# A change to a kernel

A Trainium2 kernel in raw Bass. Each change is traced through the code before it is run; then its result is given, and at the end why.

## The inputs

From the reference program:

~~~python
D_MODEL = 2048
BATCH = 1
SEQ = 512
DEPTH = 1
DEC_BATCH = 8
DEC_SEQ = 16
PAST_LEN = 256
CHUNK = 64
GLA_HEADS = 4
GLA_DK = D_MODEL // 2
GLA_DV = D_MODEL
GLA_DK_HEAD = GLA_DK // GLA_HEADS
GLA_DV_HEAD = GLA_DV // GLA_HEADS
GLA_GATE_RANK = 16
GLA_GATE_NORM = 16.0
CONV_CH = D_MODEL // 2
CONV_WIDTH = 31
PEER_HEADS = 8
PEER_NKEYS = 128
PEER_EXPERTS = PEER_NKEYS * PEER_NKEYS
PEER_DQ = 256
PEER_DQ_HALF = PEER_DQ // 2
PEER_TOPK = 16
PEER_BLOCK = 128
EPS = 1e-6
IN_WIDTHS = (GLA_DK, GLA_DK, GLA_DV, GLA_DV, GLA_GATE_RANK, 2 * CONV_CH, D_MODEL, D_MODEL)
D_IN = GLA_DK * 2 + GLA_DV * 2 + GLA_GATE_RANK + 2 * CONV_CH + 2 * D_MODEL
kernel_name = 'hybrid_gla_conformer_peer_stream_step'
_drawn_inputs = setup_inputs
def setup_inputs(seed: int = 0) -> dict:
    key = jax.random.key(seed)
    ks = jax.random.split(key, 32)
    D = D_MODEL
    L = DEPTH
    def nrm(k, shape, s):
        return jax.random.normal(k, shape, jnp.float32) * s
    return {
        'x_prompt': nrm(ks[0], (BATCH, SEQ, D), 1.0),
        'x_sample': nrm(ks[1], (DEC_BATCH, DEC_SEQ, D), 1.0),
        'state_gla': nrm(ks[2], (L, DEC_BATCH, GLA_HEADS, GLA_DK_HEAD, GLA_DV_HEAD), 0.1),
        'cache_conv': nrm(ks[3], (L, DEC_BATCH, CONV_WIDTH - 1, CONV_CH), 0.5),
        'c_prompt': nrm(ks[4], (BATCH, D), 1.0),
        'c_sample': nrm(ks[5], (DEC_BATCH, D), 1.0),
        'w_ada': nrm(ks[6], (L, D, 6 * D), 0.5 * D ** -0.5),
        'b_ada': nrm(ks[7], (L, 6 * D), 0.02),
        'g_pre_mix': 1.0 + nrm(ks[8], (L, D), 0.02),
        'g_post_mix': 1.0 + nrm(ks[9], (L, D), 0.02),
        'w_in': nrm(ks[10], (L, D, D_IN), D ** -0.5),
        'w_alpha_up': nrm(ks[11], (L, GLA_GATE_RANK, GLA_DK), GLA_GATE_RANK ** -0.5),
        'b_alpha': nrm(ks[12], (L, GLA_DK), 0.1),
        'g_gla_out': 1.0 + nrm(ks[13], (L, GLA_DV_HEAD), 0.02),
        'w_gla_o': nrm(ks[14], (L, GLA_DV, D), GLA_DV ** -0.5),
        'w_dw': nrm(ks[15], (L, CONV_WIDTH, CONV_CH), CONV_WIDTH ** -0.5),
        'b_dw': nrm(ks[16], (L, CONV_CH), 0.02),
        'g_conv_ln': 1.0 + nrm(ks[17], (L, CONV_CH), 0.02),
        'b_conv_ln': nrm(ks[18], (L, CONV_CH), 0.02),
        'w_conv_o': nrm(ks[19], (L, CONV_CH, D), CONV_CH ** -0.5),
        'w_out': nrm(ks[20], (L, D, D), D ** -0.5),
        'g_pre_ffn': 1.0 + nrm(ks[21], (L, D), 0.02),
        'g_post_ffn': 1.0 + nrm(ks[22], (L, D), 0.02),
        'w_pq': nrm(ks[23], (L, D, PEER_HEADS * PEER_DQ), D ** -0.5),
        'k_sub1': nrm(ks[24], (L, PEER_NKEYS, PEER_DQ_HALF), PEER_DQ_HALF ** -0.5),
        'k_sub2': nrm(ks[25], (L, PEER_NKEYS, PEER_DQ_HALF), PEER_DQ_HALF ** -0.5),
        'u_exp': nrm(ks[26], (L, PEER_EXPERTS, D), D ** -0.5),
        'v_exp': nrm(ks[27], (L, PEER_EXPERTS, D), 0.25),
    }
def setup_inputs(seed=0):
    import zlib
    import numpy as np
    out = dict(_drawn_inputs(seed))
    spreads = {}
    factors = {'g_gla_out': 2.719, 'b_conv_ln': 2.904, 'g_post_ffn': 8.0}
    for name, (base, spread) in spreads.items():
        noise = np.random.default_rng([zlib.crc32(name.encode()), seed]).standard_normal(out[name].shape)
        drawn = base * np.exp(spread * noise) if base else spread * noise
        out[name] = __import__('jax').numpy.asarray(drawn.astype(out[name].dtype))
    for name, factor in factors.items():
        out[name] = (out[name] * factor).astype(out[name].dtype)
    return out
~~~

## The kernel

This version passes the check below. Parts that the changes do not touch are left out, as marked.

~~~python
from contextlib import ExitStack, contextmanager
import numpy as np
import concourse.bass as bass
from concourse import mybir
F32 = mybir.dt.float32
F32R = mybir.dt.float32r
U32 = mybir.dt.uint32
ALU = mybir.AluOpType
ACT = mybir.ActivationFunctionType
AX = mybir.AxisListType
P = 128
D = 2048
NP_TOK = 512
STREAMS = 8
ST_TOK = 16
NTOK = NP_TOK + STREAMS * ST_TOK
TT = NTOK // P
TP = NP_TOK // P
KD = D // P
NSEQ = 1 + STREAMS
# ... lines 21 to 23 left out
DVH = 512
DK = HEADS * DKH
DV = HEADS * DVH
RANK = 16
CC = 1024
CT = CC // P
TAPS = 31
HIST = TAPS - 1
# ... lines 32 to 35 left out
EPS = 1e-6
GATE_NORM = 16.0
NCOL = 512
QK = 4
QPC = KD // QK
# ... lines 41 to 46 left out
K_ID, K_CUMP, K_RESTP, K_CUMS, K_RESTS, K_ONES, K_IOTA = (P * n for n in range(7))
K_INDP = 7 * P
K_INDS = K_INDP + 2
# ... lines 50 to 52 left out
DN = ND * P
GT = tuple(range(ND, TT))
UNIT = 1024
# ... lines 56 to 68 left out
    spread = np.zeros((NSEQ, NTOK), np.float32)
# ... lines 70 to 75 left out
        self.eng, self.sem, self.base, self.n = eng, sem, 0, 0
    def mark(self, ins):
        ins.then_inc(self.sem, 1)
        self.n += 1
        return ins
    def sync(self, back=0):
        self.eng.wait_ge(self.sem, self.base + (self.n - back))
    def enter(self, i, per):
        self.outer, self.before = (self.base, self.n), self.base + self.n
        self.base, self.n, self.per = i * per + self.before, 0, per
    def leave_step(self):
        assert self.n == self.per, (self.n, self.per)
    def leave(self, steps):
        self.base, self.n = self.before + steps * self.per, 0
# ... lines 90 to 93 left out
def _build(nc, a, stack):
    stage_sems = []
    def sem(name):
        stage_sems.append(nc.alloc_semaphore(name))
        return stage_sems[-1]
    @contextmanager
    def stage():
        before = len(stage_sems)
        with ExitStack() as st, nc.Block() as block:
            yield st, block
        nc.clear_and_free_semaphores(stage_sems[before:])
        del stage_sems[before:]
        nc.all_engine_barrier()
    def dram(name, shape, dt=F32):
        return nc.dram_tensor(name, shape, dt).ap()
# ... lines 109 to 114 stand in the diff
    d_u = dram("d_u", (NTOK, CC))
    d_o = dram("d_o", (NTOK, DV))
    d_mb, d_m, d_mix = (dram(n, (NTOK, D)) for n in ("d_mb", "d_m", "d_mix"))
    d_x2, d_h2, d_q = (dram(n, (NTOK, D)) for n in ("d_x2", "d_h2", "d_q"))
# ... lines 119 to 125 stand in the diff
    half = 4 * TT * KD * P
    act_hi = nc.alloc_sbuf_tensor_at("act_hi", [P, TT, KD, P], F32R, offset=area)
    act_lo = nc.alloc_sbuf_tensor_at("act_lo", [P, TT, KD, P], F32R, offset=area + half)
# ... lines 129 to 132 left out
    ps = stack.enter_context(nc.psum_tensor("ps", [P, 8, NCOL], F32))
    ident = kc[:, K_ID:K_ID + P]
# ... lines 135 to 138 left out
    acc_done = sem("acc_done")
    bank_free = sem("bank_free")
# ... lines 141 to 143 left out
    t_taken = sem("t_taken")
    t_hi = sem("t_hi")
    store_gate = sem("store_gate")
    links = {}
    def link(eng, name):
        if name not in links:
            links[name] = Link(eng, {"act": l_act, "dve": l_dve, "pool": l_pool}[name])
        links[name].eng = eng
        return links[name]
    def load_quarter(sp, c, q, src):
        sp.wait_ge(w_split, c * QPC + (q + 1))
        sp.dma_start(w_in_st[:, q], src).then_inc(w_landed[q], 16)
    def split_hi(act, c, q, sums):
        act.wait_ge(w_landed[q], c * 16 + 16)
        if q == 1:
            act.wait_ge(acc_done, sums)
        else:
            act.wait_ge(w_used, c * (QPC - 1) + max(q, 1))
        act.activation(w_hi[:, q % 2], w_in_st[:, q], ACT.Copy).then_inc(w_hi_done, 1)
    def split_lo(dve, c, q):
        dve.wait_ge(w_hi_done, c * QPC + (q + 1))
        dve.tensor_tensor(w_lo[:, q % 2], w_in_st[:, q], w_hi[:, q % 2].bitcast(F32),
                          ALU.subtract).then_inc(w_split, 1)
# ... lines 167 to 170 left out
    def multiply_chunk(pe, c, g, quarters=QPC, q0=0, between=None):
# ... lines 172 to 188 left out
    def rows(w, col, q):
        return w[q * QK * P:(q + 1) * QK * P, bass.ds(col, NCOL)].rearrange("(k p) n -> p k n", p=P)
    NA = 6 * D // NCOL
# ... lines 192 to 194 left out
    with stage() as (st, block):
# ... lines 196 to 199 left out
        mod = sb(st, "mod", [NSEQ, 6 * D])
        g9 = sb(st, "n1_g9", [NSEQ, D])
        mod_t = sb(st, "mod_t", [P, 2, KD, 10])
        nss = sb(st, "n1_ss", [P, 4, TT])
        s_c, s_b, s_csplit, s_modout = sem("s_c"), sem("s_b"), sem("s_csplit"), sem("s_modout")
        s_csig, mod_read = sem("s_csig"), sem("mod_read")
        s_g9, x_in = sem("n1_g9"), [sem(f"n1_x{t}") for t in range(TT)]
        x_squared, x_var, x_std, x_rstd, x_scaled = (
# ... lines 208 to 215 stand in the diff
        def _(sp):
            sp.dma_start(c_in[:], a["cT"]).then_inc(s_c, 16)
            for c in range(NA):
                for q in range(QPC):
                    load_quarter(sp, c, q, a["w_ada"][c * QPC + q])
            for q in range(QPC):
                load_quarter(sp, NA, q, rows(a["w_in"], C_Q, q))
        @block.gpsimd
        def _(pool):
            pool.dma_start(kc[:], a["consts"]).then_inc(s_const, 16)
            pool.dma_start(mod[:], a["b_ada"].broadcast_to([NSEQ, 6 * D])).then_inc(s_b, 16)
            for t in range(TT):
# ... lines 228 to 233 stand in the diff
                rows_k = x_t[:, TP, k].rearrange("p (j n) -> p j n", j=STREAMS)
                by_stream = [mod_t[:, m, k, 1:NSEQ].unsqueeze(2).broadcast_to([P, STREAMS, ST_TOK]) for m in range(2)]
# ... lines 236 to 244 stand in the diff
            act.wait_ge(s_c, 16)
            act.activation(c_sig[:], c_in[:], ACT.Sigmoid).then_inc(s_csig, 1)
# ... lines 247 to 274 left out
            for c in range(NA):
                for q in range(QPC):
                    split_hi(act, c, q, c + 1)
                extras(c)
            split_hi(act, NA, 0, 0)
# ... lines 280 to 285 stand in the diff
            lk.mark(dve.tensor_tensor(c_in[:], c_in[:], c_sig[:], ALU.mult))
            lk.sync()
            lk.mark(dve.tensor_copy(c_hi[:, :, 0:NSEQ], c_in[:]))
# ... lines 289 to 296 left out
            def extras(c):
# ... lines 298 to 303 left out
                if c == MT - 1:
                    dve.wait_ge(s_g9, 16)
                    dve.wait_ge(mod_read, 8)
                    dve.scalar_tensor_tensor(out=mod[:, D:2 * D], in0=mod[:, D:2 * D], scalar=1.0, in1=g9[:],
                                             op0=ALU.add, op1=ALU.mult).then_inc(gain_done, 1)
                if c == MT + 1:
                    dve.wait_ge(mt_ready, 1)
# ... lines 311 to 316 stand in the diff
            split_lo(dve, 0, 0)
            for c in range(NA):
                for q in range(1, QPC):
# ... lines 320 to 324 left out
        def _(pe):
# ... lines 326 to 330 left out
            for c in range(NA):
# ... lines 332 to 352 left out
                if c == MT:
                    pe.wait_ge(gain_done, 1)
                    for m in range(2 * KD):
# ... lines 356 to 361 stand in the diff
    t_count = [0]
    def transpose_group(pe, G, g, src):
        pe.wait_ge(t_taken, G + 1)
        for j in range(4):
            mm = pe.transpose(ps[:, 4 + g, j * P:(j + 1) * P], src[:, j * P:(j + 1) * P], ident)
        mm.then_inc(t_ready, 1)
    def take_hi(act, G, g, t):
        act.wait_ge(t_ready, G + 1)
        act.activation(act_hi[:, bass.ds(t, 1), 4 * g:4 * g + 4].rearrange("p o j n -> p (o j n)"),
                       ps[:, 4 + g], ACT.Copy).then_inc(t_hi, 1)
    def take_lo(dve, G, g, t):
        dve.wait_ge(t_hi, G + 1)
        dve.tensor_tensor(act_lo[:, bass.ds(t, 1), 4 * g:4 * g + 4].rearrange("p o j n -> p (o j n)"),
# ... lines 375 to 512 stand in the diff
    c_v0 = c_q0 + 2 * NHALF
    c_u0 = c_v0 + DV // NCOL
# ... lines 515 to 522 left out
    at = np.cumsum([0, NTOK, HIST + NP_TOK, STREAMS * (HIST + ST_TOK), NP_TOK, NTOK - NP_TOK, TAPS + 1]).tolist()
# ... lines 524 to 536 left out
        ob = sb(st, "ob", [P, TT, NCOL])
# ... lines 538 to 544 left out
        ob_free, kout_free = sem("ob_free"), sem("kout_free")
        s_ob = [sem(f"s_ob{t}") for t in range(TT)]
# ... lines 547 to 675 left out
        def take(act, g, outs, func, dst=None):
# ... lines 677 to 847 left out
        ob = sb(st, "ob4", [P, TT, NCOL])
        mean, rstd = xw[:, 0:NTOK], xw[:, NTOK:2 * NTOK]
        sq = xw[:, 2 * NTOK:4 * NTOK].rearrange("p (a n) -> p a n", a=2)
        s_lnp, s_sum, s_mean, s_cent, s_sq, s_var = (sem("c4_" + n) for n in ("lnp", "sum", "mean", "cent", "sq", "var"))
        s_std, s_norm, s_silu, s_yhi, s_ylo, s_vs = (sem("c4_" + n) for n in ("std", "norm", "silu", "yhi", "ylo", "vs"))
        ob_free, s_gate = sem("c4_obfree"), sem("c4_gate")
        s_ob = [sem(f"c4_ob{t}") for t in range(TT)]
        s_cache = sem("s_cache")
        @block.sync
        def _(sp):
            sp.dma_start(lnp[:], a["lnp"]).then_inc(s_lnp, 16)
            with sp.Fori(0, N_CV) as i:
                for q in range(QPC):
                    load_quarter(sp, i + c_cv0, q, rows(a["w_conv_o"], i * (2 * NCOL) + q // 2 * NCOL, q % 2))
# ... lines 862 to 976 left out
    with stage() as (st, block):
        NS = 3
# ... lines 979 to 989 left out
        sq = sb(st, "sq", [P, DVH])
        ss = sb(st, "ss3", [P, TT, 4])
# ... lines 992 to 995 left out
        s_zero = sem("s_zero")
# ... lines 997 to 1173 left out
        def _(dve):
# ... lines 1175 to 1198 left out
            with dve.Fori(0, HEADS) as h:
                lk.enter(h, NU + TT)
                dve.wait_ge(s_dec, h * 16 + 16)
                for t in range(TT):
# ... lines 1203 to 1216 left out
                    dve.scalar_tensor_tensor(out=o_sb[:, t % NS], in0=ps[:, 2 + t % 2], scalar=ss[:, t, 3:4],
                                             in1=rt[:, t % NS], op0=ALU.mult, op1=ALU.mult).then_inc(post_done, 1)
                    if t == TP:
                        for j in range(STREAMS):
# ... lines 1221 to 1227 stand in the diff
            ob = sb(st, name + "_ob", [P, TT, NCOL])
            s_x = [sem(f"{name}_x{g}") for g in range(4)]
            ob_free, s_gate = sem(name + "_obfree"), sem(name + "_gate")
            s_ob = [sem(f"{name}_ob{t}") for t in range(TT)]
# ... lines 1232 to 1235 left out
            def _(sp):
                for q in range(QPC):
                    load_quarter(sp, c0, q, rows(weight, 0, q))
                if src is not None:
                    with sp.Fori(0, TT) as t:
                        for g in range(4):
                            sp.wait_ge(t_taken, t * 4 + (G0 + g + 1))
                            sp.dma_start(xt[:, g], src[bass.ds(t * P, P), g * NCOL:(g + 1) * NCOL]).then_inc(s_x[g], 16)
# ... lines 1244 to 1249 stand in the diff
                with pool.Fori(0, n_ch) as i:
                    for t in range(TT):
                        pool.wait_ge(bank_free, (i + g0) * TT + (TT + t + 1))
                        pool.sem_inc(store_gate, 1)
                        pool.dma_start(dst[t * P:(t + 1) * P, bass.ds(i * NCOL, NCOL)], ob[:, t]).then_inc(s_ob[t], 16)
                    for t in range(TT):
                        pool.wait_ge(s_ob[t], i * 16 + 16)
                        pool.sem_inc(ob_free, 1)
            @block.tensor
            def _(pe):
                if src is not None:
                    with pe.Fori(0, TT) as t:
                        for g in range(4):
                            pe.wait_ge(s_x[g], t * 16 + 16)
                            transpose_group(pe, t * 4 + (G0 + g), g, xt[:, g])
                    pe.wait_ge(t_taken, G0 + 4 * TT + 4)
                with pe.Fori(0, n_ch) as i:
                    multiply_chunk(pe, i + c0, i + g0)
            @block.scalar
            def _(act):
# ... lines 1270 to 1276 left out
                def step(i, last):
                    for q in range(1, QPC):
                        split_hi(act, i + c0, q, (i + g0) * TT + acc_base)
                        if q == 1 and gated:
                            act.wait_ge(bank_free, (i + g0) * TT + TT)
                            for t in range(TT):
# ... lines 1283 to 1289 stand in the diff
                            act.wait_ge(acc_done, (i + g0) * TT + (acc_base + t + 1))
                            act.wait_ge(ob_free, i * TT + (t + 1))
                            act.activation(ob[:, t], ps[:, t], ACT.Copy).then_inc(bank_free, 1)
# ... lines 1293 to 1296 left out
            def _(dve):
                lk = link(dve, "dve")
                split_lo(dve, c0, 0)
                if src is not None:
                    with dve.Fori(0, TT) as t:
                        for g in range(4):
                            take_lo(dve, t * 4 + (G0 + g), g, t)
# ... lines 1304 to 1310 stand in the diff
                        for t in range(TT):
                            dve.wait_ge(acc_done, (i + g0) * TT + (acc_base + t + 1))
                            dve.wait_ge(ob_free, i * TT + (t + 1))
# ... lines 1314 to 1316 left out
                with dve.Fori(0, n_ch - 1) as i:
# ... lines 1318 to 1320 left out
                    if gated:
                        lk.leave_step()
# ... lines 1323 to 1337 stand in the diff
    put_all = sb(stack, "put_all", [P, TT * SLOTS], U32)
    lk = link(None, "dve")
    route(nc, a, stage, sem, sb, kc, ps, (idx_all, wt_all, put_all), d_q, d_mod, d_post, d_wT, lk)
# ... lines 1341 to 1346 left out
def route(nc, a, stage, sem, sb, kc, ps, route_sb, d_q, d_mod, d_post, d_wT, lk):
    idx_all, wt_all, put_all = route_sb
    ident = kc[:, K_ID:K_ID + P]
    NH = 2 * PH
    with stage() as (st, block):
# ... lines 1352 to 1368 left out
        s_q, s_keys, q_turned, q_taken = sem("r_q"), sem("r_keys"), sem("r_turned"), sem("r_taken")
        q_free = sem("r_qfree")
# ... lines 1371 to 1381 stand in the diff
            pool.wait_ge(s_clear, 16 * NZ)
            pool.wait_ge(route_done, 1)
            for s in range(SLOTS):
                if s % TOPK == 0 and s > 0:
                    pool.wait_ge(s_put, 16 * s)
                put_weights(pool, d_wT, put_all, wt_all, s, s_put)
            pool.wait_ge(s_put, 16 * SLOTS)
# ... lines 1389 to 1406 stand in the diff
            with pe.Fori(0, TT) as t:
                pe.wait_ge(s_q, t * 16 + 16)
# ... lines 1409 to 1439 left out
        def _(dve):
            lk.eng = dve
# ... lines 1442 to 1449 stand in the diff
            def top16(n, values, best, where):
                for r in range(2):
                    eight = slice(8 * r, 8 * r + 8)
# ... lines 1453 to 1517 left out
def experts(nc, a, stage, sem, sb, ps, route_sb, act_hi, act_lo, area, d_post, d_wT, d_g, d_x2, d_h2):
    idx_all, wt_all, put_all = route_sb
    half = 4 * TT * KD * P
    spare = 4 * ND * KD * P
    NG = len(GT)
    NS = NG * SLOTS
# ... lines 1524 to 1547 left out
        ss = sb(st, "x_ss", [P, TT, 4])
# ... lines 1549 to 1559 left out
        s_put = sem("x_put")
        x_in = [sem(f"x_x{t}") for t in range(TT)]
        p_in = [sem(f"x_p{g}") for g in range(2)]
        s_ss, s_ms, s_sd, s_rs, s_f, y_done, s_y = (sem("x_" + n) for n in ("ss", "ms", "sd", "rs", "f", "y", "out"))
# ... lines 1564 to 1802 left out
    k, spread = constants()
# ... lines 1804 to 1850 left out
~~~

## The check

Each version is built for the chip and then run in the instruction-level simulator with its race detector on. The run must end, and the outputs must be finite and agree with the reference within bounds. A version can fail by a data race, a semaphore race, a deadlock, NaN or inf, wrong values, a read of memory that it has not written, or a refusal by the build. The simulator fills memory that was never written with NaN and refuses most reads of bytes that still belong to an earlier tile. The race detector takes semaphore waits and drains, with what follows from them, as order. Queue order serves between TensorE's matmuls and transposes, except in the row-tile case below; on another engine it does not order a compute instruction's write after an earlier compute instruction's read, whatever the distance. It also counts as data races, when nothing orders them, two engines on one PSUM bank and 32-partition quadrant, reads included; two matmuls from different row tiles of one tiling mode into one bank and quadrant; and two Pool instructions in which different Q7 cores both read or both write the same 16 partitions, the cores being counted from each operand's start partition. A wait on an engine's compute instruction covers its earlier compute instructions. Most reads of SBUF or PSUM bytes last written under another tensor's name are refused, padding included.

## Change 1, to the kernel above

~~~diff
--- before.py
+++ after.py
@@ -109,6 +109,7 @@
     def sb(st, name, shape, dt=F32):
         return st.enter_context(nc.sbuf_tensor(name, shape, dt))
     d_mod = dram("d_mod", (NSEQ, 6 * D))
+    d_mod2t = dram("d_mod2t", (P, 2 * KD * 10))
     d_qin, d_kin, d_kout = (dram(n, (NTOK, DK)) for n in ("d_qin", "d_kin", "d_kout"))
     d_v, d_r = dram("d_v", (NTOK, DV)), dram("d_r", (NTOK, DV))
     d_gates = dram("d_gates", (NTOK, 2 * D))
@@ -119,7 +120,7 @@
     d_decay = dram("d_decay", (P, DK // P, 2 * TP + STREAMS))
     d_wT = dram("d_wT", (NKEY, P, DN))
     d_g = dram("d_g", (NKEY, P, DN))
-    d_post = dram("d_post", (NSEQ, D))
+    d_post = d_mod[:, 5 * D:6 * D]
     kc = sb(stack, "kc", [P, K_END])
     area = -(-nc.sbuf_base // 32) * 32
     sb(stack, "act_area", [P, 2 * TT * KD * P])
@@ -208,8 +209,9 @@
             sem("n1_" + n) for n in ("squared", "var", "std", "rstd", "scaled"))
         xt_ready, xt_taken = sem("n1_turned"), sem("n1_taken")
         gain_done, mt_ready, mt_taken = sem("n1_gain"), sem("n1_mtready"), sem("n1_mttaken")
+        m2_ready, m2_taken, m2_clear = sem("n2_mtready"), sem("n2_mttaken"), sem("n2_mtclear")
         h_prompt, h_sample, h_hi = sem("n1_prompt"), sem("n1_sample"), sem("n1_hi")
-        SCALE0, TURN0, MT, AFF0 = 7, 8, 10, 14
+        SCALE0, TURN0, MT, AFF0, POST1, SCALE2 = 7, 8, 10, 14, 12, 20
         def affine_ks(c):
             return range(2 * (c - AFF0), 2 * (c - AFF0) + 2) if AFF0 <= c < AFF0 + KD // 2 else ()
         @block.sync
@@ -228,6 +230,8 @@
                 pool.dma_start(x_rows[:, t], a["x"][t * P:(t + 1) * P, :]).then_inc(x_in[t], 16)
             pool.dma_start(g9[:], a["g_pre_mix"].broadcast_to([NSEQ, D])).then_inc(s_g9, 16)
             pool.wait_ge(s_const, 16)
+            pool.wait_ge(gain_done, 1)
+            pool.dma_start(g9[:], a["g_post_mix"].broadcast_to([NSEQ, D])).then_inc(s_g9, 16)
             pool.wait_ge(mt_taken, 1)
             pool.wait_ge(xt_taken, GROUPS)
             for k in range(KD):
@@ -236,9 +240,14 @@
                 pool.tensor_tensor(rows_k, rows_k, by_stream[1], ALU.mult).then_inc(h_sample, 1)
                 pool.wait_ge(h_sample, 2 * k + 1)
                 pool.tensor_tensor(rows_k, rows_k, by_stream[0], ALU.add).then_inc(h_sample, 1)
-            pool.wait_ge(mod_read, NA)
+            for n, name in ((1, "g_pre_ffn"), (2, "g_post_ffn")):
+                pool.wait_ge(gain_done, n + 1)
+                pool.dma_start(g9[:], a[name].broadcast_to([NSEQ, D])).then_inc(s_g9, 16)
+            pool.wait_ge(m2_taken, 1)
+            pool.dma_start(d_mod2t, mod_t[:].rearrange("p m k s -> p (m k s)")).then_inc(s_modout, 16)
+            pool.wait_ge(gain_done, 4)
             pool.dma_start(d_mod, mod[:]).then_inc(s_modout, 16)
-            pool.wait_ge(s_modout, 16)
+            pool.wait_ge(s_modout, 32)
         @block.scalar
         def _(act):
             act.sem_inc(w_split, QPC)
@@ -280,6 +289,7 @@
         @block.vector
         def _(dve):
             lk = link(dve, "dve")
+            dve.memset(ps[:, 3, 0:2 * KD * 10], 0.0).then_inc(m2_clear, 1)
             lk.mark(dve.memset(c_hi[:].bitcast(F32), 0.0))
             lk.mark(dve.memset(c_lo[:].bitcast(F32), 0.0))
             dve.wait_ge(s_csig, 1)
@@ -311,6 +321,22 @@
                     dve.tensor_copy(mod_t[:].rearrange("p m k s -> p (m k) s")[:, :, 0:NSEQ],
                                     ps[:, 2, 0:2 * KD * 10].rearrange("p (m s) -> p m s", s=10)[:, :, 0:NSEQ]
                                     ).then_inc(mt_taken, 1)
+                if c == POST1 or c == NA - 1:
+                    n, at = (1, 2 * D) if c == POST1 else (3, 5 * D)
+                    dve.wait_ge(s_g9, 16 * (n + 1))
+                    dve.wait_ge(mod_read, c + 1)
+                    dve.tensor_tensor(mod[:, at:at + D], mod[:, at:at + D], g9[:], ALU.mult).then_inc(gain_done, 1)
+                if c == SCALE2:
+                    dve.wait_ge(s_g9, 48)
+                    dve.wait_ge(mod_read, c + 1)
+                    dve.scalar_tensor_tensor(out=mod[:, 4 * D:5 * D], in0=mod[:, 4 * D:5 * D], scalar=1.0, in1=g9[:],
+                                             op0=ALU.add, op1=ALU.mult).then_inc(gain_done, 1)
+                if c == NA - 1:
+                    dve.wait_ge(m2_ready, 1)
+                    dve.wait_ge(h_prompt, KD)
+                    dve.wait_ge(h_sample, 2 * KD)
+                    dve.tensor_copy(mod_t[:].rearrange("p m k s -> p (m k s)"), ps[:, 3, 0:2 * KD * 10]
+                                    ).then_inc(m2_taken, 1)
                 for k in affine_ks(c - 1):
                     dve.wait_ge(h_hi, k + 1)
                     dve.tensor_tensor(act_lo[:, :, k], x_t[:, :, k], act_hi[:, :, k].bitcast(F32), ALU.subtract)
@@ -356,6 +382,13 @@
                         mm = pe.transpose(ps[:, 2, 10 * m:10 * m + NSEQ], mod[:, m * P:(m + 1) * P],
                                           kc[0:NSEQ, K_ID:K_ID + NSEQ])
                     mm.then_inc(mt_ready, 1)
+                if c == SCALE2 + 1:
+                    pe.wait_ge(gain_done, 3)
+                    pe.wait_ge(m2_clear, 1)
+                    for m in range(2 * KD):
+                        mm = pe.transpose(ps[:, 3, 10 * m:10 * m + NSEQ], mod[:, 3 * D + m * P:3 * D + (m + 1) * P],
+                                          kc[0:NSEQ, K_ID:K_ID + NSEQ])
+                    mm.then_inc(m2_ready, 1)
     chunks = NA
     sums = 0
     acc_base = 1 + NA
@@ -375,138 +408,6 @@
                           ps[:, 4 + g],
                           act_hi[:, bass.ds(t, 1), 4 * g:4 * g + 4].rearrange("p o j n -> p (o j n)").bitcast(F32),
                           ALU.subtract).then_inc(t_taken, 1)
-    def norm_stage(name, src, col_shift, col_scale, g_row, G0, credit, residual=None):
-        with stage() as (st, block):
-            xt = sb(st, name + "_x", [P, D])
-            ht = sb(st, name + "_h", [P, D])
-            gain = sb(st, name + "_gain", [NSEQ, D])
-            shift = sb(st, name + "_shift", [NSEQ, D])
-            g9 = ht[0:NSEQ]
-            rowsel = sb(st, name + "_rowsel", [NSEQ, P])
-            ss = sb(st, name + "_ss", [P, 8])
-            if residual is not None:
-                post = sb(st, name + "_post", [NSEQ, D])
-                xr = sb(st, name + "_xr", [P, D])
-                gp = xt[0:NSEQ]
-                s_xr, s_mss, s_mvar, s_mstd, s_x2, s_kept, xr_free = (
-                    sem(name + n) for n in ("_xr", "_mss", "_mvar", "_mstd", "_x2", "_kept", "_xrfree"))
-            s_mod, s_x = sem(name + "_mod"), sem(name + "_x")
-            s_gain, s_ss, s_var, s_std = (sem(name + n) for n in ("_gain", "_ss", "_var", "_std"))
-            e_ready = sem(name + "_eready")
-            h_ready = sem(name + "_hready")
-            n_e = 8 if residual is None else 12
-            @block.sync
-            def _(sp):
-                sp.dma_start(gain[:], d_mod[:, col_scale:col_scale + D]).then_inc(s_mod, 16)
-                sp.dma_start(shift[:], d_mod[:, col_shift:col_shift + D]).then_inc(s_mod, 16)
-                sp.dma_start(g9, g_row.broadcast_to([NSEQ, D])).then_inc(s_mod, 16)
-                if residual is not None:
-                    sp.dma_start(post[:], d_mod[:, 2 * D:3 * D]).then_inc(s_mod, 16)
-                    sp.dma_start(gp, a["g_post_mix"].broadcast_to([NSEQ, D])).then_inc(s_mod, 16)
-                    sp.wait_ge(s_gain, 2)
-                with sp.Fori(0, TT) as t:
-                    if residual is None:
-                        sp.wait_ge(h_ready, t * 4 + 2)
-                    else:
-                        sp.wait_ge(xr_free, t + 1)
-                        sp.dma_start(xr[:], residual[bass.ds(t * P, P), :]).then_inc(s_xr, 16)
-                    sp.dma_start(xt[:], src[bass.ds(t * P, P), :]).then_inc(s_x, 16)
-                    sp.dma_start(rowsel[:], a["spread"][:, bass.ds(t * P, P)]).then_inc(s_x, 16)
-            @block.scalar
-            def _(act):
-                if credit:
-                    act.sem_inc(t_taken, 4)
-                act.sem_inc(h_ready, 2)
-                act.wait_ge(s_gain, 1 if residual is None else 2)
-                with act.Fori(0, TT) as t:
-                    act.wait_ge(s_x, t * 32 + 32)
-                    act.wait_ge(t_taken, t * 4 + (G0 + 4))
-                    if residual is not None:
-                        act.wait_ge(xr_free, t + 1)
-                        act.activation(ht[:], xt[:], ACT.Square, accum_out=ss[:, 4:5]).then_inc(s_mss, 1)
-                        act.wait_ge(s_mvar, t + 1)
-                        act.activation(ss[:, 6:7], ss[:, 5:6], ACT.Sqrt).then_inc(s_mstd, 1)
-                        act.wait_ge(s_x2, t * 4 + 4)
-                    act.activation(ht[:], xt[:], ACT.Square, accum_out=ss[:, 0:1]).then_inc(s_ss, 1)
-                    act.wait_ge(s_var, t + 1)
-                    act.activation(ss[:, 2:3], ss[:, 1:2], ACT.Sqrt).then_inc(s_std, 1)
-                    for g in range(4):
-                        take_hi(act, t * 4 + (G0 + g), g, t)
-            @block.vector
-            def _(dve):
-                lk = link(dve, "dve")
-                dve.wait_ge(s_mod, 48 if residual is None else 80)
-                dve.scalar_tensor_tensor(out=gain[:], in0=gain[:], scalar=1.0, in1=g9,
-                                         op0=ALU.add, op1=ALU.mult).then_inc(s_gain, 1)
-                if residual is not None:
-                    dve.tensor_tensor(post[:], post[:], gp, ALU.mult).then_inc(s_gain, 1)
-                with dve.Fori(0, TT) as t:
-                    lk.enter(t, 5 + (5 if residual is not None else 0))
-                    if residual is not None:
-                        dve.wait_ge(s_mss, t + 1)
-                        dve.tensor_scalar(ss[:, 5:6], ss[:, 4:5], 1.0 / D, EPS, ALU.mult, ALU.add).then_inc(s_mvar, 1)
-                        dve.wait_ge(s_mstd, t + 1)
-                        lk.mark(dve.reciprocal(ss[:, 7:8], ss[:, 6:7]))
-                        lk.sync()
-                        dve.wait_ge(s_xr, t * 16 + 16)
-                        for g in range(4):
-                            cols = slice(g * NCOL, (g + 1) * NCOL)
-                            dve.wait_ge(e_ready, t * n_e + (g + 1))
-                            lk.mark(dve.scalar_tensor_tensor(out=xt[:, cols], in0=xt[:, cols], scalar=ss[:, 7:8],
-                                                             in1=ps[:, g % 4], op0=ALU.mult, op1=ALU.mult))
-                            lk.sync()
-                            dve.tensor_tensor(xt[:, cols], xt[:, cols], xr[:, cols], ALU.add).then_inc(s_x2, 1)
-                        dve.wait_ge(s_x2, t * 4 + 4)
-                    dve.wait_ge(s_ss, t + 1)
-                    dve.tensor_scalar(ss[:, 1:2], ss[:, 0:1], 1.0 / D, EPS, ALU.mult, ALU.add).then_inc(s_var, 1)
-                    dve.wait_ge(s_std, t + 1)
-                    lk.mark(dve.reciprocal(ss[:, 3:4], ss[:, 2:3]))
-                    lk.sync()
-                    for g in range(4):
-                        cols = slice(g * NCOL, (g + 1) * NCOL)
-                        dve.wait_ge(e_ready, t * n_e + (n_e - 8 + 2 * g + 1))
-                        lk.mark(dve.scalar_tensor_tensor(out=ht[:, cols], in0=xt[:, cols], scalar=ss[:, 3:4],
-                                                         in1=ps[:, g % 2], op0=ALU.mult, op1=ALU.mult))
-                        dve.wait_ge(e_ready, t * n_e + (n_e - 8 + 2 * g + 2))
-                        lk.sync()
-                        dve.tensor_tensor(ht[:, cols], ht[:, cols], ps[:, 2 + g % 2], ALU.add).then_inc(h_ready, 1)
-                        if g > 0:
-                            take_lo(dve, t * 4 + (G0 + g - 1), g - 1, t)
-                    take_lo(dve, t * 4 + (G0 + 3), 3, t)
-                    lk.leave_step()
-                lk.leave(TT)
-            if residual is not None:
-                @block.gpsimd
-                def _(pool):
-                    pool.sem_inc(xr_free, 1)
-                    with pool.Fori(0, TT) as t:
-                        pool.wait_ge(s_x2, t * 4 + 4)
-                        pool.sem_inc(store_gate, 1)
-                        pool.dma_start(d_x2[bass.ds(t * P, P), :], xt[:]).then_inc(s_kept, 16)
-                        pool.wait_ge(h_ready, t * 4 + 6)
-                        pool.sem_inc(store_gate, 1)
-                        pool.dma_start(d_h2[bass.ds(t * P, P), :], ht[:]).then_inc(s_kept, 16)
-                        pool.wait_ge(s_kept, t * 32 + 32)
-                        pool.sem_inc(xr_free, 1)
-            @block.tensor
-            def _(pe):
-                pe.wait_ge(s_gain, 1 if residual is None else 2)
-                with pe.Fori(0, TT) as t:
-                    pe.wait_ge(s_x, t * 32 + 32)
-                    if residual is not None:
-                        pe.wait_ge(h_ready, t * 4 + 2)
-                        for g in range(4):
-                            pe.matmul(ps[:, g], rowsel[:], post[:, g * NCOL:(g + 1) * NCOL], start=True,
-                                      stop=True).then_inc(e_ready, 1)
-                        pe.wait_ge(s_x2, t * 4 + 4)
-                    for g in range(4):
-                        cols = slice(g * NCOL, (g + 1) * NCOL)
-                        pe.wait_ge(h_ready, t * 4 + (g + 1))
-                        pe.matmul(ps[:, g % 2], rowsel[:], gain[:, cols], start=True, stop=True).then_inc(e_ready, 1)
-                        pe.matmul(ps[:, 2 + g % 2], rowsel[:], shift[:, cols], start=True, stop=True).then_inc(e_ready, 1)
-                    for g in range(4):
-                        pe.wait_ge(h_ready, t * 4 + (g + 3))
-                        transpose_group(pe, t * 4 + (G0 + g), g, ht[:, g * NCOL:(g + 1) * NCOL])
     t_groups = 0
     NHALF = DK // NCOL
     c_q0 = NA
@@ -1221,7 +1122,7 @@
                             update(h, NCI + j)
                 lk.leave_step()
             lk.leave(HEADS)
-    def project_stage(name, weight, dst, c0, g0, src=None, G0=0, gated=False, credit=False):
+    def project_stage(name, weight, dst, c0, g0, src=None, G0=0, gated=False, credit=False, then=None):
         n_ch = D // NCOL
         with stage() as (st, block):
             xt = sb(st, name + "_x", [P, 4, NCOL])
@@ -1244,6 +1145,9 @@
                 with sp.Fori(1, n_ch) as i:
                     for q in range(QPC):
                         load_quarter(sp, i + c0, q, rows(weight, i * NCOL, q))
+                if then is not None:
+                    for q in range(QPC):
+                        load_quarter(sp, c0 + n_ch, q, rows(then, 0, q))
             @block.gpsimd
             def _(pool):
                 pool.sem_inc(ob_free, TT)
@@ -1283,7 +1187,7 @@
                                 tile = (slice(t * P, (t + 1) * P), bass.ds(i * NCOL, NCOL))
                                 act.dma_start(gt[:, t], d_gates[tile]).then_inc(s_gate, 16)
                                 act.dma_start(mt[:, t], d_mb[tile]).then_inc(s_gate, 16)
-                    if not last:
+                    if not last or then is not None:
                         split_hi(act, i + (c0 + 1), 0, acc_base)
                     if not gated:
                         for t in range(TT):
@@ -1304,7 +1208,7 @@
                 def step(i, last):
                     for q in range(1, QPC):
                         split_lo(dve, i + c0, q)
-                    if not last:
+                    if not last or then is not None:
                         split_lo(dve, i + (c0 + 1), 0)
                     if gated:
                         dve.wait_ge(s_gate, i * (32 * TT) + 32 * TT)
@@ -1323,15 +1227,242 @@
                 if gated:
                     lk.leave(n_ch - 1)
                 step(n_ch - 1, True)
+    def mid_stage(c_m, g_m, c_p, g_p, G0):
+        n_ch = D // NCOL
+        room = -(-nc.sbuf_base // 32) * 32
+        rows2 = nc.alloc_sbuf_tensor_at("n2_rows", [P, TT, D], F32, offset=area)
+        turned2 = nc.alloc_sbuf_tensor_at("n2_turned", [P, TT, KD, P], F32, offset=area + half)
+        with stage() as (st, block):
+            room = -(-nc.sbuf_base // 32) * 32
+            sb(st, "mid_room", [P, 6 * NCOL])
+            xt = nc.alloc_sbuf_tensor_at("mid_x", [P, 4, NCOL], F32, offset=room)
+            xres = nc.alloc_sbuf_tensor_at("mid_res", [P, D], F32, offset=room)
+            postc = nc.alloc_sbuf_tensor_at("mid_post", [P, 2, NCOL], F32, offset=room + 16 * NCOL)
+            ob = nc.alloc_sbuf_tensor_at("mid_ob", [P, TT, NCOL], F32, offset=room)
+            x2 = sb(st, "mid_x2", [P, TT, D])
+            m2t = sb(st, "mid_m2t", [P, 2, KD, 10])
+            grow = x2[:, 0]
+            sqs = sb(st, "mid_sqs", [P, TT, n_ch])
+            ns = sb(st, "mid_ns", [P, 8, TT])
+            s_x = [sem(f"mid_x{g}") for g in range(4)]
+            s_m2t, post_in, mo_sq, mo_out = sem("mid_m2t"), sem("mid_postin"), sem("mid_mosq"), sem("mid_moout")
+            v1_sum, v1_var, v1_std, v1_rstd = (sem("mid_1" + n) for n in ("sum", "var", "std", "rstd"))
+            x_in, x2_done = sem("mid_xin"), sem("mid_x2done")
+            v2_sq, v2_var, v2_std, v2_rstd = (sem("mid_2" + n) for n in ("sq", "var", "std", "rstd"))
+            scaled, nt_ready, nt_taken = sem("mid_scaled"), sem("mid_ntready"), sem("mid_nttaken")
+            h_prompt, h_sample, h_hi, h_lo = (sem("mid_h" + n) for n in ("prompt", "sample", "hi", "lo"))
+            x2_kept, rows_in, rows_used, row_h, h_kept = (
+                sem("mid_" + n) for n in ("x2kept", "rowsin", "rowsused", "rowh", "hkept"))
+            ob_free, s_ob = sem("mid_obfree"), [sem(f"mid_ob{t}") for t in range(TT)]
+            def last_mo(t):
+                return (g_m + n_ch - 1) * TT + acc_base + t + 1
+            @block.sync
+            def _(sp):
+                for t in range(TT):
+                    for g in range(4):
+                        sp.wait_ge(t_taken, t * 4 + (G0 + g + 1))
+                        sp.dma_start(xt[:, g], d_m[t * P:(t + 1) * P, g * NCOL:(g + 1) * NCOL]).then_inc(s_x[g], 16)
+                    if t == 0:
+                        sp.dma_start(m2t[:].rearrange("p m k s -> p (m k s)"), d_mod2t).then_inc(s_m2t, 16)
+                for i in range(n_ch):
+                    if i > 0:
+                        for q in range(QPC):
+                            load_quarter(sp, c_m + i, q, rows(a["w_out"], i * NCOL, q))
+                        sp.wait_ge(mo_out, i * TT)
+                    at = slice(2 * D + i * NCOL, 2 * D + (i + 1) * NCOL)
+                    sp.dma_start(postc[:, 0], d_mod[0:1, at].broadcast_to([P, NCOL])).then_inc(post_in, 16)
+                    for j in range(STREAMS):
+                        sp.dma_start(postc[j * ST_TOK:(j + 1) * ST_TOK, 1],
+                                     d_mod[1 + j:2 + j, at].broadcast_to([ST_TOK, NCOL])).then_inc(post_in, 16)
+                sp.wait_ge(t_taken, G0 + 4 * TT + 4)
+                sp.dma_start(xres[:], a["x"][0:P, :]).then_inc(x_in, 16)
+                for q in range(QPC):
+                    load_quarter(sp, c_p, q, rows(a["w_pq"], 0, q))
+                for t in range(1, TT):
+                    sp.wait_ge(x2_done, t)
+                    sp.dma_start(xres[:], a["x"][t * P:(t + 1) * P, :]).then_inc(x_in, 16)
+                for i in range(1, n_ch):
+                    for q in range(QPC):
+                        load_quarter(sp, c_p + i, q, rows(a["w_pq"], i * NCOL, q))
+            @block.gpsimd
+            def _(pool):
+                for t in range(TT):
+                    pool.wait_ge(x2_done, t + 1)
+                    pool.dma_start(d_x2[t * P:(t + 1) * P, :], x2[:, t]).then_inc(x2_kept, 16)
+                pool.wait_ge(s_m2t, 16)
+                pool.wait_ge(nt_taken, 4 * TT)
+                for k in range(KD):
+                    rows_k = turned2[:, TP, k].rearrange("p (j n) -> p j n", j=STREAMS)
+                    by_stream = [m2t[:, m, k, 1:NSEQ].unsqueeze(2).broadcast_to([P, STREAMS, ST_TOK]) for m in range(2)]
+                    pool.tensor_tensor(rows_k, rows_k, by_stream[1], ALU.mult).then_inc(h_sample, 1)
+                    pool.wait_ge(h_sample, 2 * k + 1)
+                    pool.tensor_tensor(rows_k, rows_k, by_stream[0], ALU.add).then_inc(h_sample, 1)
+                def row_load(n, kind, at):
+                    if kind == 0:
+                        pool.dma_start(grow, d_mod[0:1, at:at + D].broadcast_to([P, D])).then_inc(rows_in, 16)
+                        return n + 16
+                    for j in range(STREAMS):
+                        pool.dma_start(grow[j * ST_TOK:(j + 1) * ST_TOK],
+                                       d_mod[1 + j:2 + j, at:at + D].broadcast_to([ST_TOK, D])).then_inc(rows_in, 16)
+                    return n + 16 * STREAMS
+                pool.wait_ge(x2_kept, 16 * TT)
+                pool.wait_ge(scaled, TT)
+                for i, t in enumerate((TP - 1, TP)):
+                    for m, at in enumerate((4 * D, 3 * D)):
+                        pool.wait_ge(rows_used, 2 * i + m)
+                        row_load(0, i, at)
+                    pool.wait_ge(row_h, i + 1)
+                    pool.dma_start(d_h2[t * P:(t + 1) * P, :], x2[:, t]).then_inc(h_kept, 16)
+                pool.sem_inc(ob_free, TT)
+                for i in range(n_ch):
+                    for t in range(TT):
+                        pool.wait_ge(bank_free, (g_p + i) * TT + (TT + t + 1))
+                        pool.dma_start(d_q[t * P:(t + 1) * P, i * NCOL:(i + 1) * NCOL], ob[:, t]).then_inc(s_ob[t], 16)
+                    for t in range(TT):
+                        pool.wait_ge(s_ob[t], i * 16 + 16)
+                        pool.sem_inc(ob_free, 1)
+                pool.wait_ge(h_kept, 32)
+            @block.tensor
+            def _(pe):
+                for t in range(TT):
+                    for g in range(4):
+                        pe.wait_ge(s_x[g], t * 16 + 16)
+                        transpose_group(pe, t * 4 + (G0 + g), g, xt[:, g])
+                pe.wait_ge(t_taken, G0 + 4 * TT + 4)
+                for i in range(n_ch):
+                    multiply_chunk(pe, c_m + i, g_m + i)
+                for t in range(TT):
+                    pe.wait_ge(scaled, t + 1)
+                    for g in range(4):
+                        if t > 0:
+                            pe.wait_ge(nt_taken, 4 * (t - 1) + g + 1)
+                        for j in range(4):
+                            mm = pe.transpose(ps[:, 4 + g, j * P:(j + 1) * P],
+                                              rows2[:, t, (4 * g + j) * P:(4 * g + j + 1) * P], ident)
+                        mm.then_inc(nt_ready, 1)
+                def h_there(q):
+                    pe.wait_ge(h_lo, 4 * q + 4)
+                h_there(0)
+                multiply_chunk(pe, c_p, g_p, between=lambda q: h_there(min(q + 1, QPC - 1)))
+                for i in range(1, n_ch):
+                    multiply_chunk(pe, c_p + i, g_p + i)
+            @block.scalar
+            def _(act):
+                for t in range(TT):
+                    for g in range(4):
+                        take_hi(act, t * 4 + (G0 + g), g, t)
+                for i in range(n_ch):
+                    for q in range(1, QPC):
+                        split_hi(act, c_m + i, q, (g_m + i) * TT + acc_base)
+                    split_hi(act, c_m + i + 1, 0, acc_base)
+                    for t in range(TT):
+                        act.wait_ge(acc_done, (g_m + i) * TT + acc_base + t + 1)
+                        if i + t > 0:
+                            act.wait_ge(mo_sq, i * TT + t)
+                        act.activation(ps[:, 7], ps[:, t], ACT.Square, accum_out=sqs[:, t, i:i + 1]).then_inc(mo_sq, 1)
+                act.wait_ge(v1_var, 1)
+                act.activation(ns[:, 1], ns[:, 0], ACT.Sqrt).then_inc(v1_std, 1)
+                for t in range(TT):
+                    act.wait_ge(x2_done, t + 1)
+                    act.activation(turned2[:, t].rearrange("p k n -> p (k n)"), x2[:, t], ACT.Square,
+                                   accum_out=ns[:, 3, t:t + 1]).then_inc(v2_sq, 1)
+                act.wait_ge(v2_var, 1)
+                act.activation(ns[:, 5], ns[:, 4], ACT.Sqrt).then_inc(v2_std, 1)
+                act.wait_ge(v2_rstd, 1)
+                for t in range(TT):
+                    act.activation(rows2[:, t], x2[:, t], ACT.Copy, scale=ns[:, 6, t:t + 1]).then_inc(scaled, 1)
+                act.wait_ge(s_m2t, 16)
+                act.wait_ge(nt_taken, 4 * TT)
+                for k in range(KD):
+                    act.activation(turned2[:, 0:TP, k], turned2[:, 0:TP, k], ACT.Identity, scale=m2t[:, 1, k, 0:1],
+                                   bias=m2t[:, 0, k, 0:1]).then_inc(h_prompt, 1)
+                    if k > 0:
+                        act.wait_ge(h_prompt, k)
+                        act.wait_ge(h_sample, 2 * k)
+                        act.activation(act_hi[:, :, k - 1], turned2[:, :, k - 1], ACT.Copy).then_inc(h_hi, 1)
+                act.wait_ge(h_prompt, KD)
+                act.wait_ge(h_sample, 2 * KD)
+                act.activation(act_hi[:, :, KD - 1], turned2[:, :, KD - 1], ACT.Copy).then_inc(h_hi, 1)
+                for i in range(n_ch):
+                    for q in range(1, QPC):
+                        split_hi(act, c_p + i, q, (g_p + i) * TT + acc_base)
+                    if i < n_ch - 1:
+                        split_hi(act, c_p + i + 1, 0, acc_base)
+                    for t in range(TT):
+                        act.wait_ge(acc_done, (g_p + i) * TT + (acc_base + t + 1))
+                        act.wait_ge(ob_free, i * TT + (t + 1))
+                        act.activation(ob[:, t], ps[:, t], ACT.Copy).then_inc(bank_free, 1)
+            @block.vector
+            def _(dve):
+                lk = link(dve, "dve")
+                for t in range(TT):
+                    for g in range(4):
+                        take_lo(dve, t * 4 + (G0 + g), g, t)
+                for i in range(n_ch):
+                    for q in range(1, QPC):
+                        split_lo(dve, c_m + i, q)
+                    split_lo(dve, c_m + i + 1, 0)
+                    dve.wait_ge(post_in, (i + 1) * 16 * (1 + STREAMS))
+                    for t in range(TT):
+                        dve.wait_ge(acc_done, (g_m + i) * TT + (acc_base + t + 1))
+                        dve.tensor_tensor(x2[:, t, i * NCOL:(i + 1) * NCOL], ps[:, t], postc[:, t // TP],
+                                          ALU.mult).then_inc(mo_out, 1)
+                        dve.wait_ge(mo_out, i * TT + t + 1)
+                        dve.wait_ge(mo_sq, i * TT + t + 1)
+                        dve.sem_inc(bank_free, 1)
+                dve.tensor_reduce(ns[:, 7], sqs[:], AX.X, ALU.add).then_inc(v1_sum, 1)
+                dve.wait_ge(v1_sum, 1)
+                dve.tensor_scalar(ns[:, 0], ns[:, 7], 1.0 / D, EPS, ALU.mult, ALU.add).then_inc(v1_var, 1)
+                dve.wait_ge(v1_std, 1)
+                dve.reciprocal(ns[:, 2], ns[:, 1]).then_inc(v1_rstd, 1)
+                dve.wait_ge(v1_rstd, 1)
+                for t in range(TT):
+                    dve.wait_ge(x_in, 16 * t + 16)
+                    dve.scalar_tensor_tensor(out=x2[:, t], in0=x2[:, t], scalar=ns[:, 2, t:t + 1], in1=xres[:],
+                                             op0=ALU.mult, op1=ALU.add).then_inc(x2_done, 1)
+                dve.wait_ge(v2_sq, TT)
+                dve.tensor_scalar(ns[:, 4], ns[:, 3], 1.0 / D, EPS, ALU.mult, ALU.add).then_inc(v2_var, 1)
+                dve.wait_ge(v2_std, 1)
+                dve.reciprocal(ns[:, 6], ns[:, 5]).then_inc(v2_rstd, 1)
+                for t in range(TT):
+                    for g in range(4):
+                        dve.wait_ge(nt_ready, 4 * t + g + 1)
+                        if g == 0:
+                            dve.wait_ge(v2_sq, TT)
+                        dve.tensor_copy(turned2[:, t, 4 * g:4 * g + 4].rearrange("p k n -> p (k n)"),
+                                        ps[:, 4 + g]).then_inc(nt_taken, 1)
+                for k in range(KD):
+                    dve.wait_ge(h_hi, k + 1)
+                    dve.tensor_tensor(act_lo[:, :, k], turned2[:, :, k], act_hi[:, :, k].bitcast(F32),
+                                      ALU.subtract).then_inc(h_lo, 1)
+                def row_step(i, m):
+                    t = TP - 1 + i
+                    before = i * 32 + m * 16 if i == 0 else 32 + m * 16 * STREAMS
+                    dve.wait_ge(rows_in, before + (16 * STREAMS if i else 16))
+                    if m == 0:
+                        dve.wait_ge(x2_kept, 16 * TT)
+                        dve.wait_ge(scaled, TT)
+                        dve.scalar_tensor_tensor(out=x2[:, t], in0=x2[:, t], scalar=ns[:, 6, t:t + 1], in1=grow,
+                                                 op0=ALU.mult, op1=ALU.mult).then_inc(rows_used, 1)
+                    else:
+                        dve.wait_ge(rows_used, 2 * i + 1)
+                        dve.tensor_tensor(x2[:, t], x2[:, t], grow, ALU.add).then_inc(rows_used, 1)
+                        dve.wait_ge(rows_used, 2 * i + 2)
+                        dve.sem_inc(row_h, 1)
+                for i in range(n_ch):
+                    for q in range(1, QPC):
+                        split_lo(dve, c_p + i, q)
+                        if i == 0 and q > 1:
+                            row_step(0, q - 2)
+                        if i == 1 and q > 1:
+                            row_step(1, q - 2)
+                    if i < n_ch - 1:
+                        split_lo(dve, c_p + i + 1, 0)
     n_ch = D // NCOL
     c_o0, g_o0 = c_cv0 + N_CV, g_cv0 + 2 * N_CV
-    project_stage("yo", a["w_gla_o"], d_m, c_o0, g_o0, src=d_o, G0=t_groups, gated=True, credit=True)
+    project_stage("yo", a["w_gla_o"], d_m, c_o0, g_o0, src=d_o, G0=t_groups, gated=True, credit=True, then=a["w_out"])
     t_groups += 4 * TT
-    project_stage("mo", a["w_out"], d_mix, c_o0 + n_ch, g_o0 + n_ch, src=d_m, G0=t_groups)
-    t_groups += 4 * TT
-    norm_stage("n2", d_mix, 3 * D, 4 * D, a["g_pre_ffn"], t_groups, False, residual=a["x"])
-    t_groups += 4 * TT
-    project_stage("pq", a["w_pq"], d_q, c_o0 + 2 * n_ch, g_o0 + 2 * n_ch)
+    mid_stage(c_o0 + n_ch, g_o0 + n_ch, c_o0 + 2 * n_ch, g_o0 + 2 * n_ch, t_groups)
     main_scope.close()
     idx_all = sb(stack, "idx_all", [P, TT * SLOTS + TOPK], U32)
     wt_all = sb(stack, "wt_all", [P, TT * SLOTS])
@@ -1371,11 +1502,8 @@
         sc_ready, sc_copied, sc_free = sem("r_scready"), sem("r_sccopied"), sem("r_scfree")
         s_ex, s_exd = sem("r_ex"), sem("r_exd")
         gate = sem("r_gate")
-        post = sb(st, "f_post", [NSEQ, D])
-        gp = sb(st, "f_gp", [NSEQ, D])
         zero = sb(st, "zero", [P, 4096])
-        s_pmod, s_pdone, s_pout, s_zero, s_clear, s_put, route_done = (
-            sem("r_" + n) for n in ("pmod", "pdone", "pout", "zero", "clear", "put", "done"))
+        s_zero, s_clear, s_put, route_done = (sem("r_" + n) for n in ("zero", "clear", "put", "done"))
         NZ = DN * P // 4096
         @block.gpsimd
         def _(pool):
@@ -1389,18 +1517,13 @@
         @block.sync
         def _(sp):
             sp.dma_start(keys[:], a["keys"]).then_inc(s_keys, 16)
-            sp.dma_start(post[:], d_mod[:, 5 * D:6 * D]).then_inc(s_pmod, 16)
-            sp.dma_start(gp[:], a["g_post_ffn"].broadcast_to([NSEQ, D])).then_inc(s_pmod, 16)
             sp.wait_ge(s_zero, 1)
             flat = d_wT.rearrange("c p n -> c (p n)")
             for z in range(NZ):
                 sp.dma_start(flat[:, z * 4096:(z + 1) * 4096], zero[:]).then_inc(s_clear, 16)
-            sp.wait_ge(s_pdone, 1)
-            sp.dma_start(d_post, post[:]).then_inc(s_pout, 16)
             with sp.Fori(0, TT) as t:
                 sp.wait_ge(q_taken, t * 4 + 4)
                 sp.dma_start(qt[:], d_q[bass.ds(t * P, P), :].rearrange("p (j n) -> p j n", j=NH)).then_inc(s_q, 16)
-            sp.wait_ge(s_pout, 16)
         @block.tensor
         def _(pe):
             pe.wait_ge(s_keys, 16)
@@ -1442,8 +1565,6 @@
             dve.sem_inc(sc_free, 1)
             lk.mark(dve.memset(idx_all[:, TT * SLOTS:], 0))
             dve.memset(zero[:], 0.0).then_inc(s_zero, 1)
-            dve.wait_ge(s_pmod, 32)
-            dve.tensor_tensor(post[:], post[:], gp[:], ALU.mult).then_inc(s_pdone, 1)
             def settle():
                 lk.sync()
                 dve.sem_inc(gate, 1)
~~~

### Trace

1. The hunks in order.
 - `d_mod2t` [128, 320] is new, and `d_post` becomes a slice of `d_mod`.
 - Stage one gains `m2_ready/m2_taken/m2_clear`, three more `g9` loads, a memset of bank 3 columns 0..319, three products on `mod`, 32 transposes into bank 3, a second fill of `mod_t`, and a second store, the two counted to 32.
 - `norm_stage` is removed.
 - `project_stage` gains `then`, which preloads and splits the next weight.
 - `mid_stage` replaces mo, n2 and pq. It aliases `rows2` on `act_hi`, `turned2` on `act_lo`, and `xt/xres/postc/ob` in one room. It uses banks 0 to 7.
 - `route` loses its post product.

2. Stage one, `g9`. Can a load overwrite a row still being read? The loads wait for `gain_done` 1, 2 and 3, and the products wait for `s_g9` 32, 48 and 64. Each load follows the product that read the previous row. The products at c=12, 20 and 23 use chunks 8..11, 16..19 and 20..23 and wait for `mod_read` 13, 21 and 24. The line that increments `mod_read` is left out, so its place relative to `extras(c)` cannot be checked.

3. Stage one, bank 3. PE waits for `m2_clear` and `gain_done` 3, then writes 9 of every 10 columns; the memset supplies the tenth. fp32 transposes clear bits, not data, so all 320 columns are written. `mod_t` is overwritten only after `h_prompt` 16 and `h_sample` 32, which cover its ACT and Pool readers. Any other users of bank 3 in this stage would be in omitted lines. Pool reaches the third `g9` load after its affine loop, and no printed wait there needs PE chunk 21, so no printed cycle exists.

4. Stores. `d_mod` is sent after `gain_done` 4, and `d_mod2t` after `m2_taken`. Both share `s_modout`, but only the full 32 is awaited. `d_post` is therefore the product that `route` used to store.

5. `then` in yo. `load_quarter(c0+4, 0)` waits for `w_split` 4c+1 with c=c0+4. The initial credit 4, plus 4(c-1)+1 splits, gives 4c+1. The last step now also splits quarter 0, so `mid_stage` starts at q=1. Counts agree.

6. Space. Mid takes 12288 + 40960 + 1280 + 80 + 160 = 54768 bytes. Stage one holds `mod` 49152 + `g9` 8192 + `mod_t` 1280 = 58624 on the same main scope, so mid needs less than a stage that already fits.

7. Room aliases. `xres` is loaded after `t_taken` G0+24, after the last transpose read of `xt`. `postc` starts at byte 8192 of the room, clear of both. `ob` (10240 bytes) covers `xres` and part of `postc`; its first write follows `x2_done` through the ACT chain. Each name is written before it is read.

8. Area aliases. `turned2` scratch squares and `rows2` writes come after ACT has waited for every `acc_done` of the mo chunks, so PE has finished reading `act_lo` and `act_hi`. DVE's `tensor_copy` into `turned2` waits for `v2_sq` 5. `act_hi` is written after `nt_taken` 20, when all `rows2` reads are done. `act_lo[:, :, k]` lands exactly on `turned2[:, :, k]` after `h_hi` k+1. These close.

9. The mo evacuation, i=0, t=0. ACT: `act.wait_ge(acc_done, (g_m + i) * TT + acc_base + t + 1)`, then `act.activation(ps[:, 7], ps[:, t], ACT.Square, ...).then_inc(mo_sq, 1)`. DVE: a wait for `post_in` 144, the same `acc_done` value, then `dve.tensor_tensor(x2[...], ps[:, t], postc[:, t // TP], ALU.mult).then_inc(mo_out, 1)`. Does anything order these two reads of bank 0? ACT never waits for `mo_out`. DVE waits for `mo_sq` 1 only after its own read. Nothing does.

10. Middle trip, i=2, t=3. ACT waits for `mo_sq` 13, its own previous square. DVE has passed `mo_sq` 13 after t=2, which covers the square of bank 2, not of bank 3. Both engines then read bank 3 on all quadrants, unordered. The last trip, i=3, t=4, is the same on bank 4. The Trainium skill's PSUM page says ScalarE-read with VectorE-read on one bank and quadrant raises `PSUM_COLLISION`, reads included, and the check counts it as a data race. The later `bank_free` increment protects only PE's next write. All 20 pairs are exposed.

11. The rest of the statistics. `sqs` is complete because DVE waited for `mo_sq` 20; `v1_*` and `v2_*` form a strict chain. `x2` is updated after `x_in` 16t+16, and `xres` is reloaded after `x2_done` t. Column slices of `m2t` are legal [P, 1] scale and bias operands.

12. Row tiles. `rows_in` reaches 16, 32, 160 and 288, equal to DVE's four waits. `grow` is `x2[:, 0]`, reused after `x2_kept` 80 and `scaled` 5. Only tiles 3 and 4 reach `d_h2`; the definition of `ND` and the reader are left out.

13. Where does `ob_free` come from? `pool.sem_inc(ob_free, TT)` follows both trips of the loop with `pool.wait_ge(row_h, i + 1)`, so it needs `row_h` 2. That increment is in `row_step(1, 1)`, run at i=1, q=3, after `split_lo(dve, c_p + 1, 1)`. This split waits for `w_hi_done` 4(c_p+1)+2, from ACT's `split_hi(act, c_p + 1, 1, ...)`. ACT comes to it only after its i=0 copies, the first behind `act.wait_ge(ob_free, 1)`.

14. Can a count break that circle? `ob_free` is fresh in this stage and has no other source before the stores. `w_hi_done` stands at 4(c_p+1)+1 after the next chunk's quarter 0. So ACT waits for Pool; Pool, at i=1, m=1, waits for `rows_used` 3; DVE waits for ACT. This is a certain hang, but in the pq phase.

15. Weighing. Two faults are certain by the code: the unordered ACT and DVE reads of one bank in mo chunk 0, and the circle over `ob_free` in pq chunk 0. The mo phase precedes the pq phase on every schedule, since pq's operands come from mo's sums. With a detector that works during the run, the bank conflict should be met first. The remaining risk is that the stall is reported in its place.

Verdict before the run: it fails with a data race (chance of passing: 2 in 100).

### Result

The version failed with a data race.

~~~text
PsumBankConflict: PSUM bank conflict (core 0): Activation READ(ps) and the earlier DVE READ(ps) both use PSUM bank 0, partitions 0-31, and nothing orders them: the earlier instruction is DVE instruction #1164 and engine Activation is only synchronized with DVE instructions through #1162.
Prior Instruction I-11466 : DVE TensorTensor wait:S[acc_done]>=186 out=[dt.float32@mid_x2_set:[[10240, 128], [1, 512]]] in=[dt.float32@ps_set:[[4096, 128], [1, 512]], dt.float32@mid_post_8531_set:[[1024, 128], [1, 512]]] op=AluOpType.mult  update:S[mid_moout]++1
Current Instruction I-11129 : ACT Activation wait:S[acc_done]>=186 out=[dt.float32@ps_set+3584:[[4096, 128], [1, 512]], dt.float32@mid_sqs_set:[[20, 128], [1, 1]]] in=[dt.float32@ps_set:[[4096, 128], [1, 512]], 0, 1, 0] func=ActivationFunctionType.Square  update:S[mid_mosq]++1
~~~

## Trying a fix

Step 9 found it: the message's I-11129 (ACT `Square`) and I-11466 (DVE `tensor_tensor`), both waiting for `acc_done` 186, read bank 0 unordered. ACT knows DVE through #1162 only, not #1164. DVE's `mo_sq` wait must precede its read. Steps 13-14's `ob_free` circle needs an earlier credit.

~~~diff
--- before.py
+++ after.py
@@ -1306,4 +1306,5 @@
                                        d_mod[1 + j:2 + j, at:at + D].broadcast_to([ST_TOK, D])).then_inc(rows_in, 16)
                     return n + 16 * STREAMS
+                pool.sem_inc(ob_free, TT)
                 pool.wait_ge(x2_kept, 16 * TT)
                 pool.wait_ge(scaled, TT)
@@ -1314,5 +1315,4 @@
                     pool.wait_ge(row_h, i + 1)
                     pool.dma_start(d_h2[t * P:(t + 1) * P, :], x2[:, t]).then_inc(h_kept, 16)
-                pool.sem_inc(ob_free, TT)
                 for i in range(n_ch):
                     for t in range(TT):
@@ -1406,8 +1406,8 @@
                     for t in range(TT):
                         dve.wait_ge(acc_done, (g_m + i) * TT + (acc_base + t + 1))
+                        dve.wait_ge(mo_sq, i * TT + t + 1)
                         dve.tensor_tensor(x2[:, t, i * NCOL:(i + 1) * NCOL], ps[:, t], postc[:, t // TP],
                                           ALU.mult).then_inc(mo_out, 1)
                         dve.wait_ge(mo_out, i * TT + t + 1)
-                        dve.wait_ge(mo_sq, i * TT + t + 1)
                         dve.sem_inc(bank_free, 1)
                 dve.tensor_reduce(ns[:, 7], sqs[:], AX.X, ALU.add).then_inc(v1_sum, 1)
~~~

Each DVE read now follows the square of its bank, and ACT's squares never wait for DVE's evacuation of the same chunk, so no circle arises. The five `ob_free` credits let ACT reach `split_hi(act, c_p + 1, 1, ...)` before Pool needs `row_h` 2; `ob` is still written only after `x2_done` 5. Counts and space are unchanged. Left-out lines, such as the `between` calls and the reader of `d_h2`, remain the likely risk. Chance of passing: 80 in 100.

The patched version passed the check.

The pass confirms both cures in the simulator; the patched version was not run on a chip. It gives up the overlap of square and product on one bank. Neither hunk was tested alone, and no run reached the `ob_free` hang. "DVE's `mo_sq` wait must precede its read" is too strong: `act.wait_ge(mo_out, i * TT + t + 1)` before ACT's square would also order the pair. The printed lines show no further such pair.

## Why change 1 failed

The Trainium skill's PSUM page decides it: two engines on one bank and 32-partition quadrant at the same time conflict, reads included. Before the change, ungated `project_stage` let ACT alone read the matmul sums from their banks, and `norm_stage` squared `xt` in SBUF.

A run on a chip would likely be harmed: the page measured ScalarE-read with VectorE-read raising `PSUM_COLLISION` (status 1004) and mostly wrong data. One `acc_done` value releases both reads, so overlap is likely.

The trace in hindsight. Step 9 decided it, and step 10 carries it to the later trips. Steps 2, 3 and 12 marked their left-out lines; step 6 also leans on an unprinted scope for its space argument.

The first result settles the doubt in step 15 about which fault is met first. The circle of steps 13 and 14 was never reached by a run, but its counts hold: ACT needs `ob_free` 1, Pool needs `rows_used` 3, DVE needs `w_hi_done` 4(c_p+1)+2. The patched version lacks it, because `pool.sem_inc(ob_free, TT)` now precedes the row loop.

To carry over. When two engines access one PSUM bank in the same 32-partition quadrant, even only to read, check that one access waits, directly or through a chain of waits, for the other. A shared wait on PE can release both at once, and a wait after the access does not order that access.
